# A change to a kernel

A Trainium2 kernel in Tile for eight cores. Each change is traced through the code before it is run; then its result is given, and at the end why.

## The inputs

From the reference program:

~~~python
D_MODEL = 1024
BATCH = 1
SEQ = 256
DEPTH = 1
D_MIX = D_MODEL
ATT_WIDTH = D_MIX // 2
RET_WIDTH = D_MIX - ATT_WIDTH
ATT_HEADS = 8
ATT_KV_HEADS = 2
ATT_HEAD_DIM = ATT_WIDTH // ATT_HEADS
IDX_HEADS = 4
IDX_DIM = 64
TOPK_MAX = 256
Q_BLOCK = 128
RET_HEADS = 4
RET_HEAD_DIM = RET_WIDTH // RET_HEADS
RET_CHUNK = 128
ROPE_BASE = 10000.0
N_BUCKETS = 32
MAX_DISTANCE = 128
N_EXPERTS = 32
TOP_K = 4
D_FF = D_MODEL
SWIGLU_ALPHA = 1.702
SWIGLU_LIMIT = 7.0
MOE_BLOCK = 256
LN_EPS = 1e-5
DN_ALPHA = (2 * DEPTH) ** 0.25
DN_BETA = (8 * DEPTH) ** -0.25
IN_SPLITS = (ATT_WIDTH, ATT_KV_HEADS * ATT_HEAD_DIM, ATT_KV_HEADS * ATT_HEAD_DIM,
             IDX_HEADS * IDX_DIM, IDX_DIM, IDX_HEADS,
             RET_WIDTH, RET_WIDTH, RET_WIDTH, RET_WIDTH)
D_IN = sum(IN_SPLITS)
kernel_name = "dsa_retention_hybrid_moe_deepnorm"
_drawn_inputs = setup_float32
def setup_float32(seed: int = 0) -> dict:
    key = jax.random.key(0)
    ks = jax.random.split(key, 20)
    f32 = jnp.float32
    D = D_MODEL
    nrm = lambda k, s: jax.random.normal(k, s, f32)
    col_scale = np.ones((D_IN,), np.float32)
    offs = np.concatenate([[0], np.cumsum(IN_SPLITS)])
    for j in (2, 8):
        col_scale[offs[j]:offs[j + 1]] = DN_BETA
    w_in = nrm(ks[3], (DEPTH, D, D_IN)) * D ** -0.5 * jnp.asarray(col_scale)
    return {
        "x": nrm(ks[0], (BATCH, SEQ, D)),
        "c": nrm(ks[1], (BATCH, D)),
        "rel_bias": nrm(ks[2], (N_BUCKETS, ATT_HEADS)) * 0.5,
        "w_ada": nrm(ks[4], (DEPTH, D, 6 * D)) * D ** -0.5 * 0.2,
        "b_ada": nrm(ks[5], (DEPTH, 6 * D)) * 0.01,
        "w_in": w_in,
        "ret_norm_g": 1.0 + 0.05 * nrm(ks[6], (DEPTH, RET_WIDTH)),
        "w_out": nrm(ks[7], (DEPTH, D_MIX, D)) * D_MIX ** -0.5 * DN_BETA,
        "ln1_g": 1.0 + 0.05 * nrm(ks[8], (DEPTH, D)),
        "ln1_b": 0.01 * nrm(ks[9], (DEPTH, D)),
        "w_router": nrm(ks[10], (DEPTH, D, N_EXPERTS)) * D ** -0.5,
        "b_router": 0.01 * nrm(ks[11], (DEPTH, N_EXPERTS)),
        "w_gate_up": nrm(ks[12], (DEPTH, N_EXPERTS, D, 2 * D_FF)) * D ** -0.5 * DN_BETA,
        "b_gate_up": 0.01 * nrm(ks[13], (DEPTH, N_EXPERTS, 2 * D_FF)),
        "w_down": nrm(ks[14], (DEPTH, N_EXPERTS, D_FF, D)) * D_FF ** -0.5 * DN_BETA,
        "b_down": 0.01 * nrm(ks[15], (DEPTH, N_EXPERTS, D)),
        "ln2_g": 1.0 + 0.05 * nrm(ks[16], (DEPTH, D)),
        "ln2_b": 0.01 * nrm(ks[17], (DEPTH, D)),
    }
def setup_float32(seed=0):
    import zlib
    import numpy as np
    out = dict(_drawn_inputs(seed))
    spreads = {}
    factors = {'b_ada': 4.021,
     'ret_norm_g': 4.169,
     'ln1_b': 4.172,
     'b_router': 7.644,
     'b_gate_up': 25.749,
     'b_down': 8.0,
     'ln2_b': 5.761,
     'rel_bias': 2.757}
    for name, (base, spread) in spreads.items():
        noise = np.random.default_rng([zlib.crc32(name.encode()), seed]).standard_normal(out[name].shape)
        drawn = base * np.exp(spread * noise) if base else spread * noise
        out[name] = __import__('jax').numpy.asarray(drawn.astype(out[name].dtype))
    for name, factor in factors.items():
        out[name] = (out[name] * factor).astype(out[name].dtype)
    return out
def setup_inputs():
    return {k: jnp.asarray(v).astype(jnp.bfloat16) for k, v in setup_float32(0).items()}
~~~

## The kernel

This version passes the check below. Parts that the changes do not touch are left out, as marked.

~~~python
# ... lines 1 to 4 stand in the diff
from concourse import bass, mybir
F32 = mybir.dt.float32
BF = mybir.dt.bfloat16
ACT = mybir.ActivationFunctionType
ALU = mybir.AluOpType
AXX = mybir.AxisListType.X
AX = ("core_a", "core_b", "hbm")
G8 = [list(range(8))]
NEG = -1.0e30
TAKEN = -3.0e38
ALPHA = 2.0 ** 0.25
# ... lines 16 to 21 stand in the diff
        "w_ada": (None, AX, None),
        "w_out": (None, None, AX),
        "w_gate_up": (None, AX, None, None),
        "b_gate_up": (None, AX, None),
        "w_down": (None, AX, None, None),
        "b_down": (None, AX, None),
    }
def _bucket(n):
    n = np.maximum(n, 0)
    nf = np.maximum(n, 1).astype(np.float32)
    large = 16 + (np.log(nf / np.float32(16)) / np.float32(math.log(128 / 16)) * np.float32(16)).astype(np.int32)
    return np.where(n < 16, n, np.minimum(large, 31))
def _constants():
    bf = ml_dtypes.bfloat16
    inv = 1.0 / (10000.0 ** (np.arange(0, 128, 2, dtype=np.float32) / 128))
    ang = np.arange(256, dtype=np.float32)[None, :] * inv[:, None]
    cos, sin = np.cos(ang), np.sin(ang)
    p = np.arange(128)
    m4 = 0.25 * (p[:, None] % 32 == p[None, :] % 32)
    su = np.zeros((128, 2, 32), np.float32)
    for u in range(2):
        su[p, u, 16 * u + p % 16] = 1.0
    wide = np.concatenate([np.concatenate([cos, cos]), np.concatenate([-sin, sin])], 1)
    hot = np.zeros((32, 512), np.float32)
    k = np.arange(256)
    hot[_bucket(255 - k), k] = 1.0
    q_of = p // 32
    q4 = np.zeros((8, 128), np.float32)
    q4[:4] = q_of[None, :] == np.arange(4)[:, None]
# ... lines 51 to 53 left out
    core, small = [], []
    for r in range(8):
# ... lines 56 to 59 left out
        dec = np.where(d >= 0, np.exp(np.maximum(d, 0) * math.log(g)), 0.0) * 128.0 ** -0.5
        dec = dec.reshape(2, 128, 128).transpose(1, 0, 2).reshape(128, 256)
        sel = np.zeros((128, 240), np.float32)
        sel[16 * r + np.arange(16), 112 + np.arange(16)] = 1.0
        core.append(np.concatenate([wide, dec, sel, m4, su.reshape(128, 64)], 1))
        sg = np.zeros((8, 128), np.float32)
        sg[r] = 1.0
        small.append(np.concatenate([q4, ind.reshape(8, 256), sg], 1))
    return hot.astype(bf), np.stack(core).astype(bf), np.stack(small).astype(bf)
class _Region:
    def __init__(self, pool, start, size):
        self.pool, self.at, self.end = pool, start, start + size
    def __call__(self, name, shape, dtype):
        n = int(np.prod(shape[1:])) * (4 if dtype == F32 else 2)
        t = self.pool.tile(list(shape), dtype, name=name, offset=self.at, tag=name)
        self.at += (n + 31) // 32 * 32
        assert self.at <= self.end, (name, self.at - self.end)
        return t
def kernel(tc, ins, outs):
    nc = tc.nc
    pid = nc.partition_id()
# ... lines 81 to 84 left out
    V, S, P, PE, SP = nc.vector, nc.scalar, nc.gpsimd, nc.tensor, nc.sync
    mm = PE.matmul
    with tc.sbuf_pool(name="sb", bufs=1) as pool, tc.psum_pool(name="ps", bufs=1) as pp, tc.tile_pool(name="dr", bufs=1, space=bass.MemoryType.DRAM) as dp:
        def at(name, shape, dtype, off):
            return pool.tile(list(shape), dtype, name=name, offset=off, tag=name)
        early = _Region(pool, 96 * KB, 32 * KB)
        mid = _Region(pool, 128 * KB, 16 * KB)
        late = _Region(pool, 144 * KB, 32 * KB)
        perm = _Region(pool, 176 * KB, 212800 - 176 * KB)
        def bank(tag, shape, dtype=F32, bufs=None):
            n = {"A": 2, "B": 4, "C": 2}[tag]
            return pp.tile(list(shape), dtype, name="ps" + tag, tag=tag, bufs=n)
        S.preload_act_table_set("natural_log_exp_and_others")
        stream = []
        def ld(out, in_, size):
            d = SP.dma_start(out=out, in_=in_)
            total = size
            for o, n in reversed(stream):
                total += n
                if total > 3 * 512 * KB:
                    tc.add_manual_dep(
                        d.ins, o.ins.name,
                        mybir.DependencyInfo(mybir.DependencyClass.Sync, mybir.DependencyReason.DATA), reason="pace")
                    break
            stream.append((d, size))
        c_col = perm("c_col", [128, 1], BF)
        wada = early("wada", [128, 6144], BF)
        x_sb = mid("x_sb", [128, 2, 1024], BF)
        vrow = mid("vrow", [128, 128], BF)
        relb = late("relb", [32, 8], BF)
        hot = late("hot", [32, 512], BF)
        ld(c_col[:], ins["c"].rearrange("o p -> p o"), 16 * KB)
        ld(wada[:, 0:2048], ins["w_ada"][0, :, 0:2048], 512 * KB)
        ld(vrow[16:64, :], ins["b_ada"].rearrange("o (k p) -> (o k) p", p=128), 16 * KB)
        ld(x_sb[:], ins["x"][0].rearrange("(u p) d -> p u d", p=128), 512 * KB)
        S.dma_start(out=relb[:], in_=ins["rel_bias"][:, :])
        S.dma_start(out=hot[:], in_=hot_d[:, :])
        S.dma_start(out=vrow[0:8, :], in_=ins["ln1_g"].rearrange("o (k p) -> (o k) p", p=128))
        S.dma_start(out=vrow[8:16, :], in_=ins["ln1_b"].rearrange("o (k p) -> (o k) p", p=128))
        S.dma_start(out=vrow[64:128, :], in_=ins["b_gate_up"].rearrange("o e (k p) -> (o e k) p", p=128))
        wi = early("wi", [128, 8, 324], BF)
        win = ins["w_in"][0]
        def load_cols(dst, lo, n):
            src = win[:, lo:lo + n] if isinstance(lo, int) else win[:, bass.ds(lo, n)]
            ld(dst, src.rearrange("(k p) c -> p k c", p=128), 2 * KB * max(n, 256))
        load_cols(wi[:], 768, 324)
        wqk = early("wqk", [128, 8, 128], BF)
        wtm = early("wtm", [128, 8, 196], BF)
        wqr = early("wqr", [128, 8, 128], BF)
        wkr = early("wkr", [128, 8, 128], BF)
        wgr = mid("wgr", [128, 8, 128], BF)
        kv = pid // 4
        hd = pid // 2
        half = pid % 2
        load_cols(wqk[:, :, 0:64], pid * 64, 64)
        load_cols(wqk[:, :, 64:128], kv * 64 + 512, 64)
        load_cols(wtm[:, :, 0:64], kv * 64 + 640, 64)
        load_cols(wkr[:], hd * 128 + 1604, 128)
        load_cols(wqr[:], hd * 128 + 1092, 128)
        load_cols(wtm[:, :, 68:196], hd * 128 + 2116, 128)
        load_cols(wgr[:], hd * 128 + 2628, 128)
        epack = early("epack", [128, 768], BF)
        wide, dec = epack[:, 0:512], epack[:, 512:768]
        ld(epack[:], core_d[bass.ds(pid, 1), :, 0:768].rearrange("o p f -> (o p) f"), 192 * KB)
        ld(wada[:, 2048:6144], ins["w_ada"][0, :, 2048:6144], 1024 * KB)
        xs = late("xs", [128, 2, 128], BF)
        woA = late("woA", [64, 8, 128], BF)
        woR = late("woR", [128, 4, 128], BF)
        wrt = late("wrt", [128, 8, 32], BF)
        brt = late("brt", [1, 32], BF)
        ppack = perm("ppack", [128, 432], BF)
        core, m4, su = ppack[:, 0:240], ppack[:, 240:368], ppack[:, 368:432]
        small = perm("small", [8, 512], BF)
# ... lines 158 to 174 stand in the diff
            gu[e] = at("gu%d" % e, [128, 8, 2048], BF, gu_off[e] * KB)
            src = ins["w_gate_up"][0, e].rearrange("(k p) f -> p k f", p=128)
            for i in range(8):
                ld(gu[e][:, i, :], src[:, i, :], 512 * KB)
        def load_dn(ea, eb):
            for e in (ea, eb):
                dn[e] = at("dn%d" % e, [128, 8, 1024], BF, dn_off[e] * KB)
            for i in range(4):
                for e in (ea, eb):
                    src = ins["w_down"][0, e].rearrange("(k p) f -> p k f", p=128)
                    ld(dn[e][:, :, 256 * i:256 * (i + 1)], src[:, :, 256 * i:256 * (i + 1)], 512 * KB)
# ... lines 186 to 200 stand in the diff
        ones = late("ones", [128, 128], BF)
# ... lines 202 to 230 stand in the diff
        V.tensor_scalar(out=sil[:, 0:1], in0=sil[:, 0:1], scalar1=1.0, scalar2=None, op0=ALU.add)
        V.reciprocal(out=sil[:, 1:2], in_=sil[:, 0:1])
# ... lines 233 to 269 stand in the diff
        for k in range(8):
            src = xT[k // 4][:, k % 4, :]
            if k % 2 == 0:
# ... lines 273 to 286 stand in the diff
        qiT = []
# ... lines 288 to 321 stand in the diff
        S.copy(out=qT[:], in_=ps[0:64, :])
        S.copy(out=kT[:], in_=ps[64:128, :])
        krT = late("krT", [128, 256], BF)
# ... lines 325 to 405 stand in the diff
        grows = perm("grows", [8, 2, 128], F32)
        ps = bank("C", [8, 2, 128])
        for i in range(2):
# ... lines 409 to 430 stand in the diff
            inc = cc.remote_dma_broadcast_einops(rF[:], rp[:].rearrange("p u f -> p (u f)"), remote_sem=recv, repeat="R p f -> S p R f")
            cc.wait_inc(recv, inc, acquire=[rF[:]])
# ... lines 433 to 438 stand in the diff
            for i in range(2):
# ... lines 440 to 446 stand in the diff
            src = zT[k // 4][:, k % 4, :]
            if k % 2 == 0:
                V.tensor_scalar(out=h2T[:, k, :], in0=src, scalar1=acol[:, k:k + 1], scalar2=bcol[:, k:k + 1], op0=ALU.mult, op1=ALU.add)
            else:
# ... lines 451 to 459 stand in the diff
        for u in range(2):
            for k in range(8):
                mm(lps[:, u, :], lhsT=h2T[:, k, u * 128:(u + 1) * 128], rhs=wrt[:, k, :], start=(k == 0), stop=False)
            mm(lps[:, u, :], lhsT=ones[0:1, :], rhs=brt[:], start=False, stop=True)
            V.tensor_copy(out=rw[:, u, 0:32], in_=lps[:, u, :])
            V.max(out=r8[:, u, :], in_=rw[:, u, 0:32])
            V.tensor_scalar(out=rz[:, u, 0:1], in0=r8[:, u, 0:1], scalar1=-1.0, scalar2=None, op0=ALU.mult)
            S.activation(out=rl[:, u, :], in_=rw[:, u, 0:32], func=ACT.Exp, bias=rz[:, u, 0:1], scale=1.0)
            V.memset(r8[:, u, 4:8], -2.0e30)
            V.match_replace(out=rw[:, u, :], in_to_replace=r8[:, u, :], in_values=rw[:, u, :], imm_value=TAKEN)
            V.tensor_scalar(out=sel[:, u, :], in0=rw[:, u, 0:32], scalar1=-2.0e38, scalar2=None, op0=ALU.is_lt)
            V.scalar_tensor_tensor(out=gate[:, u, :], in0=rl[:, u, :], scalar=1.0, in1=sel[:, u, :], op0=ALU.mult, op1=ALU.mult, accum_out=rz[:, u, 1:2])
            V.reciprocal(out=rz[:, u, 2:3], in_=rz[:, u, 1:2])
            V.tensor_scalar(out=gate[:, u, :], in0=gate[:, u, :], scalar1=rz[:, u, 2:3], scalar2=None, op0=ALU.mult)
        pos_ps = bank("C", [128, 2, 32])
        mm(pos_ps[:, 0, :], lhsT=upper[:], rhs=sel[:, 0, :], start=True, stop=True)
        mm(pos_ps[:, 1, :], lhsT=upper[:], rhs=sel[:, 1, :], start=True, stop=False)
        mm(pos_ps[:, 1, :], lhsT=ones[:], rhs=sel[:, 0, :], start=False, stop=True)
        mine = bass.ds(pid * 4, 4)
        place = perm("place", [128, 2, 4], F32)
        mg = perm("mg", [128, 2, 4], F32)
        V.tensor_scalar(out=place[:], in0=sel[:, :, mine], scalar1=-4096.0, scalar2=4096.0, op0=ALU.mult, op1=ALU.add)
        V.tensor_tensor(out=place[:], in0=place[:], in1=pos_ps[:, :, mine], op=ALU.add)
        V.tensor_copy(out=mg[:], in_=gate[:, :, mine])
        oh = late2("oh", [128, 2, 4, 64], BF)
        ohg = late2("ohg", [128, 2, 4, 64], BF)
        for u in range(2):
            V.tensor_tensor(out=oh[:, u], in0=iota[:].unsqueeze(1).to_broadcast([128, 4, 64]), in1=place[:, u, :].unsqueeze(2).to_broadcast([128, 4, 64]), op=ALU.is_equal)
        for u in range(2):
            P.tensor_tensor(out=ohg[:, u], in0=oh[:, u], in1=mg[:, u, :].unsqueeze(2).to_broadcast([128, 4, 64]), op=ALU.mult)
        xg = perm("xg", [128, 8, 256], BF)
        for b in range(4):
            ps = bank("B", [128, 2, 256])
            for j in range(2):
                k = 2 * b + j
                for u in range(2):
                    mm(ps[:, j, :], lhsT=z[:, u, k * 128:(k + 1) * 128], rhs=oh[:, u].rearrange("p e s -> p (e s)"), start=(u == 0), stop=(u == 1))
                if j == 0:
                    V.tensor_scalar(out=xg[:, k, :], in0=ps[:, j, :], scalar1=acol[:, k:k + 1], scalar2=bcol[:, k:k + 1], op0=ALU.mult, op1=ALU.add)
                else:
                    S.activation(out=xg[:, k, :], in_=ps[:, j, :], func=ACT.Identity, scale=acol[:, k:k + 1], bias=bcol[:, k:k + 1])
        pt = perm("pt", [128, 2, 2, 128], BF)
        ps = bank("C", [128, 2, 2, 128], BF)
        for pr in range(2):
            for u in range(2):
                PE.transpose(ps[:, pr, u, :], ohg[:, u, 2 * pr:2 * pr + 2, :].rearrange("p e s -> p (e s)"), ident[:])
        V.tensor_copy(out=pt[:], in_=ps[:])
        assert perm.at + 12 * KB <= 212800, perm.at + 12 * KB - 212800
# ... lines 508 to 511 left out
        def hidden(e, h):
            gp = bank("B", [128, 8, 64])
            up = bank("B", [128, 8, 64])
            for t, lo in ((gp, 0), (up, 8)):
                for f in range(8):
                    for k in range(8):
                        mm(t[:, f, :], lhsT=gu[e][:, k, (lo + f) * 128:(lo + f + 1) * 128], rhs=xg[:, k, e * 64:(e + 1) * 64], start=(k == 0), stop=(k == 7))
            w = [pool.tile([128, 8, 64], BF, name="w%d" % i, tag="w%d" % i, offset=perm.at + i * 2 * KB, bufs=2) for i in range(3)]
            ac = pool.tile([128, 8, 64], BF, name="ac", tag="ac%d" % h, offset=perm.at + (6 + h) * KB)
            bg = bgu[:, e * 16:e * 16 + 8].unsqueeze(2).to_broadcast([128, 8, 64])
            bu = bgu[:, e * 16 + 8:e * 16 + 16].unsqueeze(2).to_broadcast([128, 8, 64])
            V.tensor_tensor(out=w[0][:], in0=gp[:], in1=bg, op=ALU.add)
            V.tensor_scalar(out=w[0][:], in0=w[0][:], scalar1=7.0, scalar2=None, op0=ALU.min)
            S.activation(out=w[1][:], in_=w[0][:], func=ACT.Sigmoid, scale=1.702)
            V.tensor_tensor(out=w[2][:], in0=up[:], in1=bu, op=ALU.add)
# ... lines 527 to 545 left out
        ps = bank("C", [128, 256])
# ... lines 547 to 549 left out
        V.tensor_copy(out=x1[:], in_=ps[:])
        lnrow = tail("lnrow", [128, 2, 256], BF)
        for j in range(4):
            ps = bank("C", [128, 256])
            mm(ps[:], lhsT=small[0:4, 0:128], rhs=ln2r[:, j, :], start=True, stop=True)
            if j < 2:
                V.tensor_tensor(out=x1[:], in0=x1[:], in1=ps[:], op=ALU.mult if j == 0 else ALU.add)
            else:
                S.copy(out=lnrow[:, j - 2, :], in_=ps[:])
        pick = tail("pick", [8, 8, 128], F32)
        P.memset(pick[:], 1.0)
        P.affine_select(out=pick[:], in_=pick[:], pattern=[[1, 8], [0, 128]], compare_op=ALU.is_equal, fill=0.0, base=0, channel_multiplier=-1)
        gfb = tail("gfb", [128, 1024], F32)
        for n in range(2):
            ps = bank("A", [128, 4, 128])
            for k in range(4):
                mm(ps[:, k, :], lhsT=pick[:, 4 * n + k, :], rhs=grows[:, 1, :], start=True, stop=True)
            S.copy(out=gfb[:, n * 512:(n + 1) * 512], in_=ps[:].rearrange("p k f -> p (k f)"))
        m4f = tail("m4f", [128, 128], F32)
        P.tensor_copy(out=m4f[:], in_=m4)
        idf = tail("idf", [128, 128], F32)
        P.tensor_copy(out=idf[:], in_=ident[:])
# ... lines 572 to 575 left out
        for q in range(4):
            lo = 256 * q
            cps = bank("A", [128, 2, 256])
            for u in range(2):
                mm(cps[:, u, :], lhsT=pt[:, 0, u, :], rhs=y0[:, lo:lo + 256], start=(u == 0), stop=False, skip_group_check=True)
            yp = bank("B", [128, 256])
            down(yp[:], 1, acts, lo, 256)
            V.tensor_copy(out=y1[:, lo:lo + 256], in_=yp[:])
            for u in range(2):
                mm(cps[:, u, :], lhsT=pt[:, 1, u, :], rhs=y1[:, lo:lo + 256], start=False, stop=True, skip_group_check=True)
                V.tensor_tensor(out=ysb[:, q, u, :], in0=cps[:, u, :], in1=gfb[:, lo:lo + 256], op=ALU.mult)
        with tc.collective(replica_groups=G8, shared_outs=[ra[:]], sems=4) as cc:
            incs = []
            for q in range(4):
                incs.append(cc.remote_dma_broadcast_einops(
                    ra[:, q].rearrange("p u c -> p (u c)"), ysb[:, q].rearrange("p u c -> p (u c)"),
                    remote_sem=cc.sems[q], rearrange="R (S a) c -> S (R a) c"))
            for q in range(4):
                cc.wait_inc(cc.sems[q], incs[q], acquire=[ra[:, q]])
        r2 = bank("C", [128, 256])
        mm(r2[:], lhsT=idf[:], rhs=x1[:], start=True, stop=False, skip_group_check=True)
        for q in range(4):
            for u in range(2):
                mm(r2[32 * q:32 * q + 32, :], lhsT=su[:, 32 * u:32 * u + 32], rhs=ra[:, q, u, :], start=False, stop=(u == 1), skip_group_check=True)
        st = tail("fst", [128, 6], F32)
        mv = tail("fmv", [128, 2], F32)
        V.bn_stats(out=st[:], in_=r2[:])
        V.bn_aggr(out=mv[:], in_=st[:])
        V.scalar_tensor_tensor(out=mv[:, 1:2], in0=mv[:, 0:1], scalar=mv[:, 0:1], in1=mv[:, 1:2], op0=ALU.mult, op1=ALU.add)
        ps = bank("C", [128, 2])
        mm(ps[:], lhsT=m4f[:], rhs=mv[:], start=True, stop=True)
        fs = tail("fs", [128, 4], F32)
        V.tensor_copy(out=fs[:, 0:2], in_=ps[:])
        V.scalar_tensor_tensor(out=fs[:, 2:3], in0=fs[:, 0:1], scalar=fs[:, 0:1], in1=fs[:, 1:2], op0=ALU.mult, op1=ALU.subtract)
        S.activation(out=fs[:, 3:4], in_=fs[:, 2:3], func=ACT.Ln, bias=eps_t[:, 1:2], scale=-1.0)
        S.activation(out=fs[:, 3:4], in_=fs[:, 3:4], func=ACT.Exp, scale=-0.5)
        nm = tail("nm", [128, 256], F32)
        V.scalar_tensor_tensor(out=nm[:], in0=r2[:], scalar=fs[:, 0:1], in1=lnrow[:, 0, :], op0=ALU.subtract, op1=ALU.mult)
        ob = tail("ob", [128, 256], BF)
        V.scalar_tensor_tensor(out=ob[:], in0=nm[:], scalar=fs[:, 3:4], in1=lnrow[:, 1, :], op0=ALU.mult, op1=ALU.add)
        fin = tail("fin", [128, 4, 2, 256], BF)
        with tc.collective(replica_groups=G8, shared_outs=[fin[:]], sems=1) as cc:
            (recv,) = cc.sems
            inc = cc.remote_dma_broadcast_einops(fin[:].rearrange("p q u c -> p (q u c)"), ob[:], remote_sem=recv, repeat="R (b a) c -> S (R a) (b c)", sizes={"b": 8})
# ... lines 620 to 622 stand in the diff
~~~

## The check

Each version is built for the chip and then run in the instruction-level simulator with its race detector on. The run must end, and the outputs must be finite and agree with the reference within bounds. A version can fail by a data race, a semaphore race, a deadlock, NaN or inf, wrong values, a read of memory that it has not written, or a refusal by the build. The simulator fills memory that was never written with NaN and refuses most reads of bytes that still belong to an earlier tile. Tile gives a tile its slot at its first write; tiles of one tag take their slots in the order in which the code first writes them, while other ready work may be reordered; a deadlock over slots is found when the kernel is built. The race detector takes semaphore waits and drains, with what follows from them, as order. Queue order serves between TensorE's matmuls and transposes, except in the row-tile case below; on another engine it does not order a compute instruction's write after an earlier compute instruction's read, whatever the distance. It also counts as data races, when nothing orders them, two engines on one PSUM bank and 32-partition quadrant, reads included; two matmuls from different row tiles of one tiling mode into one bank and quadrant; and two Pool instructions in which different Q7 cores both read or both write the same 16 partitions, the cores being counted from each operand's start partition. A wait on an engine's compute instruction covers its earlier compute instructions. Most reads of SBUF or PSUM bytes last written under another tensor's name are refused, padding included.

## Change 1, to the kernel above

~~~diff
--- before.py
+++ after.py
@@ -1,4 +1,5 @@
 import math
+from contextlib import ExitStack
 import ml_dtypes
 import numpy as np
 import concourse.tile as tile
@@ -16,6 +17,7 @@
 EPS = 1e-5
 EPS_A = EPS / (ALPHA * ALPHA)
 KB = 1024
+ET = mybir.EngineType
 def input_shard_spec():
     return {
         "c": (None, AX),
@@ -158,17 +160,12 @@
         gn_col = perm("gn_col", [128, 1], BF)
         ln2r = perm("ln2r", [4, 4, 256], BF)
         bdn = perm("bdn", [4, 1024], BF)
-        P.dma_start(out=gn_col[:], in_=ins["ret_norm_g"][:, bass.ds(hd * 128, 128)].rearrange("o p -> p o"))
         ld(xs[:], ins["x"][0][:, bass.ds(pid * 128, 128)].rearrange("(u p) d -> p u d", p=128), 128 * KB)
         ld(woA[:], ins["w_out"][0, 0:512, :].rearrange("(r p) c -> p r c", p=64), 256 * KB)
         ld(woR[:], ins["w_out"][0, 512:1024, :].rearrange("(r p) c -> p r c", p=128), 256 * KB)
         ld(wrt[:], ins["w_router"][0].rearrange("(k p) e -> p k e", p=128), 128 * KB)
         ld(ppack[:], core_d[bass.ds(pid, 1), :, 768:1200].rearrange("o p f -> (o p) f"), 112 * KB)
         ld(small[:], small_d[bass.ds(pid, 1), :, :].rearrange("o p f -> (o p) f"), 8 * KB)
-        P.dma_start(out=brt[:], in_=ins["b_router"][:, :])
-        for j, nm in enumerate(("ln1_g", "ln1_b", "ln2_g", "ln2_b")):
-            P.dma_start(out=ln2r[:, j, :], in_=ins[nm].rearrange("o (q c) -> (o q) c", q=4))
-        P.dma_start(out=bdn[:], in_=ins["b_down"][0])
         gu_off, dn_off = (0, 48, 96, 144), (32, 80, 128, 32)
         gu, dn = [None] * 4, [None] * 4
         def load_gu(e):
@@ -186,15 +183,23 @@
         load_gu(0)
         load_gu(1)
         load_dn(0, 1)
+        order = ExitStack()
+        order.enter_context(tc.manual_schedule(engines={ET.PE, ET.DVE, ET.Activation, ET.Pool}))
         ident = perm("ident", [128, 128], BF)
         P.memset(ident[:], 1.0)
         P.affine_select(out=ident[:], in_=ident[:], pattern=[[1, 128]], compare_op=ALU.is_equal, fill=0.0, base=0, channel_multiplier=-1)
+        eps_t = perm("eps_t", [128, 3], F32)
+        P.memset(eps_t[:, 0:1], EPS)
+        P.memset(eps_t[:, 1:2], EPS_A)
+        P.memset(eps_t[:, 2:3], 1.0)
+        tab = late("tab", [128, 512], BF)
+        P.memset(tab[:, 256:512], NEG)
+        causal = late("causal", [128, 256], F32)
+        P.memset(causal[:], 0.0)
+        P.affine_select(out=causal[:, 128:256], in_=causal[:, 128:256], pattern=[[-1, 128]], compare_op=ALU.is_ge, fill=NEG, base=0, channel_multiplier=1)
         identf = late("identf", [128, 128], F32)
         P.memset(identf[:], 1.0)
         P.affine_select(out=identf[:], in_=identf[:], pattern=[[1, 128]], compare_op=ALU.is_equal, fill=0.0, base=0, channel_multiplier=-1)
-        causal = late("causal", [128, 256], F32)
-        P.memset(causal[:], 0.0)
-        P.affine_select(out=causal[:, 128:256], in_=causal[:, 128:256], pattern=[[-1, 128]], compare_op=ALU.is_ge, fill=NEG, base=0, channel_multiplier=1)
         upper = late("upper", [128, 128], BF)
         P.memset(upper[:], 1.0)
         P.affine_select(out=upper[:], in_=upper[:], pattern=[[1, 128]], compare_op=ALU.is_gt, fill=0.0, base=0, channel_multiplier=-1)
@@ -202,29 +207,11 @@
         P.memset(ones[:], 1.0)
         iota = perm("iota", [128, 64], F32)
         P.iota(iota[:], pattern=[[1, 64]], base=0, channel_multiplier=0, allow_small_or_imprecise_dtypes=True)
-        eps_t = perm("eps_t", [128, 3], F32)
-        P.memset(eps_t[:, 0:1], EPS)
-        P.memset(eps_t[:, 1:2], EPS_A)
-        P.memset(eps_t[:, 2:3], 1.0)
+        rw = late("rw", [128, 2, 40], F32)
+        P.memset(rw[:], -2.0e30)
         def rsqrt(out, var, which):
             S.activation(out=out, in_=var, func=ACT.Ln, bias=eps_t[:, which:which + 1], scale=1.0)
             S.activation(out=out, in_=out, func=ACT.Exp, scale=-0.5)
-        rb = late("rb", [32, 128], BF)
-        V.tensor_copy(out=rb[:], in_=relb[:, bass.ds(pid, 1)].to_broadcast([32, 128]))
-        ps = bank("C", [128, 512])
-        mm(ps[:], lhsT=rb[:], rhs=hot[:], start=True, stop=True)
-        tab = late("tab", [128, 512], BF)
-        P.memset(tab[:, 256:512], NEG)
-        S.copy(out=tab[:, 0:256], in_=ps[:, 0:256])
-        skew = dp.tile([129 * 512], BF, name="skew")
-        P.dma_start(out=skew[0:65536].rearrange("(p f) -> p f", f=512), in_=tab[:])
-        bias = []
-        for u in range(2):
-            n = 128 * (u + 1)
-            t = late("bias%d" % u, [128, n], BF)
-            o = 255 - 128 * u
-            P.dma_start(out=t[:], in_=skew[o:o + 128 * 511].rearrange("(p f) -> p f", f=511)[:, 0:n])
-            bias.append(t)
         sil = perm("sil", [128, 4], F32)
         sc2 = perm("sc2", [128, 2], BF)
         S.activation(out=sil[:, 0:1], in_=c_col[:], func=ACT.Exp, scale=-1.0)
@@ -233,37 +220,56 @@
         V.tensor_tensor(out=sil[:, 2:3], in0=sil[:, 1:2], in1=c_col[:], op=ALU.mult)
         V.tensor_copy(out=sc2[:, 0:1], in_=sil[:, 2:3])
         V.tensor_tensor(out=sc2[:, 1:2], in0=sil[:, 2:3], in1=sc2[:, 0:1], op=ALU.subtract)
-        vt = perm("vt", [128, 128], F32)
-        g1c, b1c, bada, bgu = vt[:, 0:8], vt[:, 8:16], vt[:, 16:64], vt[:, 64:128]
         mods = perm("mods", [128, 48], F32)
-        xT = []
-        def transposes():
-            for b in range(2):
-                t = bank("A", [128, 4, 256], BF)
-                for j in range(4):
-                    for u in range(2):
-                        PE.transpose(t[:, j, u * 128:(u + 1) * 128], x_sb[:, u, (4 * b + j) * 128:(4 * b + j + 1) * 128], ident[:])
-                xT.append(t)
-        def modulation(lo, n, nm):
+        def mod_partial(lo, n, nm):
             ps = bank("C", [128, n, 2])
             for j in range(n):
                 mm(ps[:, j, :], lhsT=wada[:, (lo + j) * 128:(lo + j + 1) * 128], rhs=sc2[:], start=True, stop=True)
             pay = late("pay" + nm, [128, n], F32)
-            V.tensor_reduce(out=pay[:], in_=ps[:], axis=AXX, op=ALU.add)
             got = late("got" + nm, [128, 8, n], F32)
-            if lo == 0:
-                transposes()
+            return ps, pay, got
+        def mod_exchange(pay, got):
             with tc.collective(replica_groups=G8, shared_outs=[got[:]], sems=1) as cc:
                 (recv,) = cc.sems
                 inc = cc.remote_dma_broadcast_einops(got[:], pay[:], remote_sem=recv, repeat="R p f -> S p R f")
                 cc.wait_inc(recv, inc, acquire=[got[:]])
-            if lo == 0:
-                vps = bank("C", [128, 128], BF)
-                PE.transpose(vps[:], vrow[:], ident[:])
-                V.tensor_copy(out=vt[:], in_=vps[:])
-            V.tensor_reduce(out=mods[:, lo:lo + n], in_=got[:].rearrange("p r j -> p j r"), axis=AXX, op=ALU.add)
-            V.tensor_tensor(out=mods[:, lo:lo + n], in0=mods[:, lo:lo + n], in1=bada[:, lo:lo + n], op=ALU.add)
-        modulation(0, 16, "a")
+        ps, payM, gotM = mod_partial(0, 16, "a")
+        V.tensor_reduce(out=payM[:], in_=ps[:], axis=AXX, op=ALU.add)
+        rb = late("rb", [32, 128], BF)
+        V.tensor_copy(out=rb[:], in_=relb[:, bass.ds(pid, 1)].to_broadcast([32, 128]))
+        ps = bank("C", [128, 512])
+        mm(ps[:], lhsT=rb[:], rhs=hot[:], start=True, stop=True)
+        S.copy(out=tab[:, 0:256], in_=ps[:, 0:256])
+        xT = []
+        for b in range(2):
+            t = bank("A", [128, 4, 256], BF)
+            for j in range(4):
+                for u in range(2):
+                    PE.transpose(t[:, j, u * 128:(u + 1) * 128], x_sb[:, u, (4 * b + j) * 128:(4 * b + j + 1) * 128], ident[:])
+            xT.append(t)
+        vt = perm("vt", [128, 128], F32)
+        vps = bank("C", [128, 128], BF)
+        PE.transpose(vps[:], vrow[:], ident[:])
+        V.tensor_copy(out=vt[:], in_=vps[:])
+        g1c, b1c, bada, bgu = vt[:, 0:8], vt[:, 8:16], vt[:, 16:64], vt[:, 64:128]
+        mod_exchange(payM, gotM)
+        skew = dp.tile([129 * 512], BF, name="skew")
+        P.dma_start(out=skew[0:65536].rearrange("(p f) -> p f", f=512), in_=tab[:])
+        P.tensor_copy(out=wtm[:, :, 64:68], in_=wi[:, :, 320:324])
+        bias = []
+        for u in range(2):
+            n = 128 * (u + 1)
+            t = late("bias%d" % u, [128, n], BF)
+            o = 255 - 128 * u
+            P.dma_start(out=t[:], in_=skew[o:o + 128 * 511].rearrange("(p f) -> p f", f=511)[:, 0:n])
+            bias.append(t)
+        P.dma_start(out=gn_col[:], in_=ins["ret_norm_g"][:, bass.ds(hd * 128, 128)].rearrange("o p -> p o"))
+        P.dma_start(out=brt[:], in_=ins["b_router"][:, :])
+        for j, nm in enumerate(("ln1_g", "ln1_b", "ln2_g", "ln2_b")):
+            P.dma_start(out=ln2r[:, j, :], in_=ins[nm].rearrange("o (q c) -> (o q) c", q=4))
+        P.dma_start(out=bdn[:], in_=ins["b_down"][0])
+        V.tensor_reduce(out=mods[:, 0:16], in_=gotM[:].rearrange("p r j -> p j r"), axis=AXX, op=ALU.add)
+        V.tensor_tensor(out=mods[:, 0:16], in0=mods[:, 0:16], in1=bada[:, 0:16], op=ALU.add)
         sca = perm("sca", [128, 8], F32)
         V.tensor_scalar(out=sca[:], in0=mods[:, 8:16], scalar1=1.0, scalar2=None, op0=ALU.add)
         hT = mid("hT", [128, 8, 256], BF)
@@ -273,14 +279,13 @@
                 V.tensor_scalar(out=hT[:, k, :], in0=src, scalar1=sca[:, k:k + 1], scalar2=mods[:, k:k + 1], op0=ALU.mult, op1=ALU.add)
             else:
                 S.activation(out=hT[:, k, :], in_=src, func=ACT.Identity, scale=sca[:, k:k + 1], bias=mods[:, k:k + 1])
-        def proj_t(parts):
-            ps = bank("B", [128, 256])
+        def proj_t(parts, tag="B"):
+            ps = bank(tag, [128, 256])
             for k in range(8):
                 for lo, w in parts:
                     n = w.shape[2]
                     mm(ps[lo:lo + n, :], lhsT=w[:, k, :], rhs=hT[:, k, :], start=(k == 0), stop=(k == 7), skip_group_check=True)
             return ps
-        P.tensor_copy(out=wtm[:, :, 64:68], in_=wi[:, :, 320:324])
         kiT = late("kiT", [128, 256], BF)
         ps = proj_t([(0, wi[:, :, 256:320]), (64, wi[:, :, 256:320])])
         S.copy(out=kiT[:], in_=ps[:])
@@ -288,34 +293,38 @@
         for b in range(2):
             ps = proj_t([(0, wi[:, :, b * 128:(b + 1) * 128])])
             t = late("qiT%d" % b, [128, 256], BF)
-            V.tensor_copy(out=t[:], in_=ps[:])
+            (V.tensor_copy if b == 0 else S.copy)(out=t[:], in_=ps[:])
             qiT.append(t)
         vtm = late("vtm", [128, 2, 64], BF)
         wcol = late("wcol", [128, 2, 4], F32)
-        vr = late("vr", [128, 2, 128], BF)
-        for u in range(2):
-            ps = bank("B", [128, 196])
+        for u in range(2):
+            ps = bank("C", [128, 68])
             for k in range(8):
-                mm(ps[:], lhsT=hT[:, k, u * 128:(u + 1) * 128], rhs=wtm[:, k, :], start=(k == 0), stop=(k == 7))
+                mm(ps[:], lhsT=hT[:, k, u * 128:(u + 1) * 128], rhs=wtm[:, k, 0:68], start=(k == 0), stop=(k == 7))
             V.tensor_copy(out=wcol[:, u, :], in_=ps[:, 64:68])
             S.copy(out=vtm[:, u, :], in_=ps[:, 0:64])
-            S.copy(out=vr[:, u, :], in_=ps[:, 68:196])
-        modulation(16, 32, "f")
-        acc = []
-        for u in range(2):
-            n = 128 * (u + 1)
-            a = late("acc%d" % u, [128, n], F32)
-            if u == 1:
-                late2 = _Region(pool, late.at, 4 * KB)
-            r = (mid if u == 0 else late)("relu%d" % u, [128, 4, n], F32)
-            for b in range(2):
-                ps = bank("C", [128, 2, n])
+        acc = [late("acc%d" % u, [128, 128 * (u + 1)], F32) for u in range(2)]
+        late2 = _Region(pool, late.at, 4 * KB)
+        rel = [mid("relu0", [128, 4, 128], F32), late("relu1", [128, 4, 256], F32)]
+        for b in range(2):
+            for u in (1, 0):
+                n = 128 * (u + 1)
+                ps = bank("B", [128, 2, n])
                 for j in range(2):
                     mm(ps[:, j, :], lhsT=qiT[b][64 * j:64 * j + 64, u * 128:(u + 1) * 128], rhs=kiT[64 * j:64 * j + 64, 0:n], start=True, stop=True)
-                    S.activation(out=r[:, 2 * b + j, :], in_=ps[:, j, :], func=ACT.Relu)
-            for j in range(4):
-                V.scalar_tensor_tensor(out=a[:], in0=r[:, j, :], scalar=wcol[:, u, j:j + 1], in1=(causal[:, 256 - n:256] if j == 0 else a[:]), op0=ALU.mult, op1=ALU.add)
-            acc.append(a)
+                for j in range(2):
+                    S.activation(out=rel[u][:, 2 * b + j, :], in_=ps[:, j, :], func=ACT.Relu)
+            for j in (2 * b, 2 * b + 1):
+                for u in (1, 0):
+                    n = 128 * (u + 1)
+                    V.scalar_tensor_tensor(out=acc[u][:], in0=rel[u][:, j, :], scalar=wcol[:, u, j:j + 1], in1=(causal[:, 256 - n:256] if j == 0 else acc[u][:]), op0=ALU.mult, op1=ALU.add)
+        m8 = [late("m8_%d" % u, [128, 8], F32) for u in range(2)]
+        def select(times):
+            for _ in range(times):
+                for u in (1, 0):
+                    V.max(out=m8[u][:], in_=acc[u][:])
+                for u in (1, 0):
+                    V.match_replace(out=acc[u][:], in_to_replace=m8[u][:], in_values=acc[u][:], imm_value=TAKEN)
         qT = late("qT", [64, 256], BF)
         kT = late("kT", [64, 256], BF)
         ps = proj_t([(0, wqk[:, :, 0:64]), (64, wqk[:, :, 64:128])])
@@ -325,81 +334,96 @@
         qrT = late("qrT", [128, 128], BF)
         tmp = [late("rt%d" % i, [128, 256], F32) for i in range(2)]
         own = bass.ds(half * 128, 128)
+        lg = [late("lg%d" % u, [128, 128 * (u + 1)], F32) for u in range(2)]
+        select(3)
         for w, dst, cut, n in ((wkr, krT, slice(0, 256), 256), (wqr, qrT, own, 128)):
             pa = proj_t([(0, w[:])])
             pb = proj_t([(0, w[:, :, 64:128]), (64, w[:, :, 0:64])])
-            V.tensor_tensor(out=tmp[0][:, 0:n], in0=pa[:, cut], in1=wide[:, 0:256][:, cut], op=ALU.mult)
-            V.tensor_tensor(out=tmp[1][:, 0:n], in0=pb[:, cut], in1=wide[:, 256:512][:, cut], op=ALU.mult)
+            S.copy(out=tmp[0][:, 0:n], in_=pa[:, cut])
+            S.copy(out=tmp[1][:, 0:n], in_=pb[:, cut])
+            P.tensor_tensor(out=tmp[0][:, 0:n], in0=tmp[0][:, 0:n], in1=wide[:, 0:256][:, cut], op=ALU.mult)
+            P.tensor_tensor(out=tmp[1][:, 0:n], in0=tmp[1][:, 0:n], in1=wide[:, 256:512][:, cut], op=ALU.mult)
             P.tensor_tensor(out=dst[:], in0=tmp[0][:, 0:n], in1=tmp[1][:, 0:n], op=ALU.add)
+            if n == 256:
+                for u in (1, 0):
+                    m = 128 * (u + 1)
+                    ps = bank("C", [128, m])
+                    mm(ps[:], lhsT=qT[:, u * 128:(u + 1) * 128], rhs=kT[:, 0:m], start=True, stop=True)
+                    S.activation(out=lg[u][:], in_=ps[:], func=ACT.Identity, scale=0.125)
+        for u in (1, 0):
+            P.tensor_tensor(out=lg[u][:], in0=lg[u][:], in1=bias[u][:], op=ALU.add)
+        select(2)
+        psF, payF, gotF = mod_partial(16, 32, "f")
+        V.tensor_reduce(out=payF[:], in_=psF[:], axis=AXX, op=ALU.add)
+        mod_exchange(payF, gotF)
+        vr = late("vr", [128, 2, 128], BF)
+        for u in range(2):
+            ps = bank("A", [128, 128])
+            for k in range(8):
+                mm(ps[:], lhsT=hT[:, k, u * 128:(u + 1) * 128], rhs=wtm[:, k, 68:196], start=(k == 0), stop=(k == 7))
+            S.copy(out=vr[:, u, :], in_=ps[:])
         pg = proj_t([(0, wgr[:])])
         sg = late("sg", [128, 2, 128], F32)
         S.activation(out=sg[:, 0, :], in_=pg[:, own], func=ACT.Exp, scale=-1.0)
         S.activation(out=sg[:, 1, :], in_=sg[:, 0, :], func=ACT.Ln, bias=eps_t[:, 2:3], scale=1.0)
         S.activation(out=sg[:, 1, :], in_=sg[:, 1, :], func=ACT.Exp, scale=-1.0)
-        V.scalar_tensor_tensor(out=sg[:, 0, :], in0=sg[:, 1, :], scalar=gn_col[:], in1=pg[:, own], op0=ALU.mult, op1=ALU.mult)
-        ps = bank("B", [128, 2, 128])
+        sT = bank("B", [128, 2, 128])
         for j in range(2):
-            mm(ps[:, j, :], lhsT=krT[:, j * 128:(j + 1) * 128], rhs=qrT[:], start=True, stop=True)
+            mm(sT[:, j, :], lhsT=krT[:, j * 128:(j + 1) * 128], rhs=qrT[:], start=True, stop=True)
+        select(3)
+        sm = [late("sm%d" % u, [128, 4], F32) for u in range(2)]
+        pbs = [late("pb%d" % u, [128, 128 * (u + 1)], BF) for u in range(2)]
+        for u in (1, 0):
+            V.tensor_scalar(out=acc[u][:], in0=acc[u][:], scalar1=-2.0e38, scalar2=NEG, op0=ALU.is_gt, op1=ALU.mult)
+            V.tensor_tensor(out=lg[u][:], in0=lg[u][:], in1=acc[u][:], op=ALU.add)
+            V.tensor_reduce(out=sm[u][:, 0:1], in_=lg[u][:], axis=AXX, op=ALU.max, negate=True)
+            S.activation(out=lg[u][:], in_=lg[u][:], func=ACT.Exp, bias=sm[u][:, 0:1], scale=1.0, accum_out=sm[u][:, 1:2])
         att = late("att", [128, 2, 128], BF)
-        V.tensor_tensor(out=att[:], in0=ps[:], in1=dec.rearrange("p (j i) -> p j i", j=2), op=ALU.mult)
-        ps = bank("B", [128, 128])
+        V.tensor_tensor(out=att[:], in0=sT[:], in1=dec.rearrange("p (j i) -> p j i", j=2), op=ALU.mult)
+        po = bank("B", [128, 128])
         for j in range(2):
-            mm(ps[:], lhsT=att[:, j, :], rhs=vr[:, j, :], start=(j == 0), stop=(j == 1))
+            mm(po[:], lhsT=att[:, j, :], rhs=vr[:, j, :], start=(j == 0), stop=(j == 1))
+        for u in (1, 0):
+            V.reciprocal(out=sm[u][:, 2:3], in_=sm[u][:, 1:2])
+            V.tensor_scalar(out=pbs[u][:], in0=lg[u][:], scalar1=sm[u][:, 2:3], scalar2=None, op0=ALU.mult)
         st = late("rst", [128, 6], F32)
         mv = late("rmv", [128, 4], F32)
-        V.bn_stats(out=st[:], in_=ps[:])
+        V.bn_stats(out=st[:], in_=po[:])
         V.bn_aggr(out=mv[:, 0:2], in_=st[:])
-        rsqrt(mv[:, 2:3], mv[:, 1:2], 0)
-        nrm = late("nrm", [128, 128], BF)
-        V.tensor_scalar(out=nrm[:], in0=ps[:], scalar1=mv[:, 0:1], scalar2=mv[:, 2:3], op0=ALU.subtract, op1=ALU.mult)
-        ps = bank("B", [128, 128], BF)
-        PE.transpose(ps[:], nrm[:], ident[:])
-        payR = late("payR", [128, 128], BF)
-        V.tensor_tensor(out=payR[:], in0=ps[:], in1=sg[:, 0, :], op=ALU.mult)
         payA = late("payA", [64, 256], BF)
-        for u in range(2):
-            n = 128 * (u + 1)
-            a = acc[u]
-            m8 = late("m8_%d" % u, [128, 8], F32)
-            for _ in range(8):
-                V.max(out=m8[:], in_=a[:])
-                V.match_replace(out=a[:], in_to_replace=m8[:], in_values=a[:], imm_value=TAKEN)
-            V.tensor_scalar(out=a[:], in0=a[:], scalar1=-2.0e38, scalar2=NEG, op0=ALU.is_gt, op1=ALU.mult)
-            ps = bank("B", [128, n])
-            mm(ps[:], lhsT=qT[:, u * 128:(u + 1) * 128], rhs=kT[:, 0:n], start=True, stop=True)
-            lg = late("lg%d" % u, [128, n], F32)
-            V.scalar_tensor_tensor(out=lg[:], in0=ps[:], scalar=0.125, in1=bias[u][:], op0=ALU.mult, op1=ALU.add)
-            V.tensor_tensor(out=lg[:], in0=lg[:], in1=a[:], op=ALU.add)
-            sm = late("sm%d" % u, [128, 4], F32)
-            V.tensor_reduce(out=sm[:, 0:1], in_=lg[:], axis=AXX, op=ALU.max, negate=True)
-            S.activation(out=lg[:], in_=lg[:], func=ACT.Exp, bias=sm[:, 0:1], scale=1.0, accum_out=sm[:, 1:2])
-            V.reciprocal(out=sm[:, 2:3], in_=sm[:, 1:2])
-            pb = late("pb%d" % u, [128, n], BF)
-            V.tensor_scalar(out=pb[:], in0=lg[:], scalar1=sm[:, 2:3], scalar2=None, op0=ALU.mult)
-            pt_ps = bank("B", [128, u + 1, 128], BF)
+        pTs = []
+        for u in (1, 0):
+            pt_ps = bank("B" if u else "C", [128, u + 1, 128], BF)
             for j in range(u + 1):
-                PE.transpose(pt_ps[:, j, :], pb[:, j * 128:(j + 1) * 128], ident[:])
+                PE.transpose(pt_ps[:, j, :], pbs[u][:, j * 128:(j + 1) * 128], ident[:])
             pT = late("pT%d" % u, [128, u + 1, 128], BF)
             S.copy(out=pT[:], in_=pt_ps[:])
-            po = bank("B", [64, 128])
+            pTs.append(pT)
+            if u:
+                rsqrt(mv[:, 2:3], mv[:, 1:2], 0)
+        nrm = late("nrm", [128, 128], BF)
+        V.tensor_scalar(out=nrm[:], in0=po[:], scalar1=mv[:, 0:1], scalar2=mv[:, 2:3], op0=ALU.subtract, op1=ALU.mult)
+        V.scalar_tensor_tensor(out=sg[:, 0, :], in0=sg[:, 1, :], scalar=gn_col[:], in1=pg[:, own], op0=ALU.mult, op1=ALU.mult)
+        pa = bank("C", [64, 256])
+        for u in (1, 0):
             for j in range(u + 1):
-                mm(po[:], lhsT=vtm[:, j, :], rhs=pT[:, j, :], start=(j == 0), stop=(j == u))
-            S.copy(out=payA[:, u * 128:(u + 1) * 128], in_=po[:])
+                mm(pa[:, u * 128:(u + 1) * 128], lhsT=vtm[:, j, :], rhs=pTs[1 - u][:, j, :], start=(j == 0), stop=(j == u))
+        S.copy(out=payA[:], in_=pa[:])
+        pr = bank("B", [128, 128], BF)
+        PE.transpose(pr[:], nrm[:], ident[:])
+        payR = late("payR", [128, 128], BF)
+        V.tensor_tensor(out=payR[:], in0=pr[:], in1=sg[:, 0, :], op=ALU.mult)
         mid2 = _Region(pool, 128 * KB, 16 * KB)
         agR = mid2("agR", [128, 8, 128], BF)
         agA = mid2("agA", [64, 8, 256], BF)
         with tc.collective(replica_groups=G8, shared_outs=[agR[:], agA[:]], sems=2) as cc:
             s0, s1 = cc.sems
+            i1 = cc.remote_dma_broadcast_einops(agA[:], payA[:], remote_sem=s1, repeat="R p f -> S p R f")
             i0 = cc.remote_dma_broadcast_einops(agR[:], payR[:], remote_sem=s0, repeat="R p f -> S p R f")
-            i1 = cc.remote_dma_broadcast_einops(agA[:], payA[:], remote_sem=s1, repeat="R p f -> S p R f")
+            cc.wait_inc(s1, i1, acquire=[agA[:]])
             cc.wait_inc(s0, i0, acquire=[agR[:]])
-            cc.wait_inc(s1, i1, acquire=[agA[:]])
-        acol = perm("acol", [128, 8], F32)
-        bcol = perm("bcol", [128, 8], F32)
-        V.tensor_scalar(out=acol[:], in0=mods[:, 32:40], scalar1=1.0, scalar2=None, op0=ALU.add)
-        V.tensor_tensor(out=bcol[:], in0=acol[:], in1=b1c, op=ALU.mult)
-        V.tensor_tensor(out=bcol[:], in0=bcol[:], in1=mods[:, 24:32], op=ALU.add)
-        V.tensor_tensor(out=acol[:], in0=acol[:], in1=g1c, op=ALU.mult)
+        V.tensor_reduce(out=mods[:, 16:48], in_=gotF[:].rearrange("p r j -> p j r"), axis=AXX, op=ALU.add)
+        V.tensor_tensor(out=mods[:, 16:48], in0=mods[:, 16:48], in1=bada[:, 16:48], op=ALU.add)
         gates = late("gates", [128, 16], F32)
         for i, lo in enumerate((16, 40)):
             V.tensor_scalar(out=gates[:, i * 8:i * 8 + 8], in0=mods[:, lo:lo + 8], scalar1=1.0, scalar2=1.0 / ALPHA, op0=ALU.add, op1=ALU.mult)
@@ -409,22 +433,28 @@
             PE.transpose(ps[:, i, :], gates[:, i * 8:i * 8 + 8], identf[:])
         V.tensor_copy(out=grows[:], in_=ps[:])
         smallf = late("smallf", [8, 128], F32)
-        P.tensor_copy(out=smallf[:], in_=small[:, 384:512])
+        V.tensor_copy(out=smallf[:], in_=small[:, 384:512])
         garow = late("garow", [128, 128], F32)
         ps = bank("C", [128, 128])
         mm(ps[:], lhsT=smallf[:], rhs=grows[:, 0, :], start=True, stop=True)
         V.tensor_copy(out=garow[:], in_=ps[:])
+        acol = perm("acol", [128, 8], F32)
+        bcol = perm("bcol", [128, 8], F32)
+        V.tensor_scalar(out=acol[:], in0=mods[:, 32:40], scalar1=1.0, scalar2=None, op0=ALU.add)
+        V.tensor_tensor(out=bcol[:], in0=acol[:], in1=b1c, op=ALU.mult)
+        V.tensor_tensor(out=bcol[:], in0=bcol[:], in1=mods[:, 24:32], op=ALU.add)
+        V.tensor_tensor(out=acol[:], in0=acol[:], in1=g1c, op=ALU.mult)
         ps = bank("B", [128, 2, 128])
         for u in range(2):
+            for h in range(8):
+                mm(ps[:, u, :], lhsT=agA[:, h, u * 128:(u + 1) * 128], rhs=woA[:, h, :], start=(h == 0), stop=False)
             for h in range(4):
-                mm(ps[:, u, :], lhsT=agR[:, 2 * h + u, :], rhs=woR[:, h, :], start=(h == 0), stop=False)
-            for h in range(8):
-                mm(ps[:, u, :], lhsT=agA[:, h, u * 128:(u + 1) * 128], rhs=woA[:, h, :], start=False, stop=(h == 7))
+                mm(ps[:, u, :], lhsT=agR[:, 2 * h + u, :], rhs=woR[:, h, :], start=False, stop=(h == 3))
         rp = late("rp", [128, 2, 128], BF)
         rt = tmp[0][:].rearrange("p (u f) -> p u f", u=2)
         for u in range(2):
             V.tensor_tensor(out=rt[:, u, :], in0=ps[:, u, :], in1=garow[:], op=ALU.mult)
-        V.tensor_tensor(out=rp[:], in0=rt, in1=xs[:], op=ALU.add)
+            V.tensor_tensor(out=rp[:, u, :], in0=rt[:, u, :], in1=xs[:, u, :], op=ALU.add)
         rF = mid2("rF", [128, 8, 256], BF)
         with tc.collective(replica_groups=G8, shared_outs=[rF[:]], sems=1) as cc:
             (recv,) = cc.sems
@@ -433,6 +463,7 @@
         z = perm("z", [128, 2, 1024], BF)
         h2T = mid2("h2T", [128, 8, 256], BF)
         zT = [bank("A", [128, 4, 256], BF) for _ in range(2)]
+        mvs = []
         for u in range(2):
             st = late("lst%d" % u, [128, 2, 6], F32)
             mv = late("lmv%d" % u, [128, 4], F32)
@@ -440,7 +471,15 @@
                 V.bn_stats(out=st[:, i, :], in_=rF[:, 4 * i:4 * i + 4, u * 128:(u + 1) * 128])
             V.bn_aggr(out=mv[:, 0:2], in_=st[:])
             rsqrt(mv[:, 2:3], mv[:, 1:2], 1)
-            V.tensor_scalar(out=z[:, u, :].rearrange("p (r f) -> p r f", r=8), in0=rF[:, :, u * 128:(u + 1) * 128], scalar1=mv[:, 0:1], scalar2=mv[:, 2:3], op0=ALU.subtract, op1=ALU.mult)
+            mvs.append(mv)
+            if u == 1:
+                V.tensor_scalar(out=mv[:, 3:4], in0=mv[:, 0:1], scalar1=mv[:, 2:3], scalar2=-1.0, op0=ALU.mult, op1=ALU.mult)
+                S.activation(out=z[:, 1, 0:512].rearrange("p (r f) -> p r f", r=4), in_=rF[:, 0:4, 128:256], func=ACT.Identity, scale=mv[:, 2:3], bias=mv[:, 3:4])
+        mv = mvs[0]
+        V.tensor_scalar(out=z[:, 0, :].rearrange("p (r f) -> p r f", r=8), in0=rF[:, :, 0:128], scalar1=mv[:, 0:1], scalar2=mv[:, 2:3], op0=ALU.subtract, op1=ALU.mult)
+        mv = mvs[1]
+        V.tensor_scalar(out=z[:, 1, 512:1024].rearrange("p (r f) -> p r f", r=4), in0=rF[:, 4:8, 128:256], scalar1=mv[:, 0:1], scalar2=mv[:, 2:3], op0=ALU.subtract, op1=ALU.mult)
+        for u in range(2):
             for k in range(8):
                 PE.transpose(zT[k // 4][:, k % 4, u * 128:(u + 1) * 128], z[:, u, k * 128:(k + 1) * 128], ident[:])
         for k in range(8):
@@ -451,9 +490,7 @@
                 S.activation(out=h2T[:, k, :], in_=src, func=ACT.Identity, scale=acol[:, k:k + 1], bias=bcol[:, k:k + 1])
         sel = late2("sel", [128, 2, 32], BF)
         gate = late2("gate", [128, 2, 32], F32)
-        rw = late2("rw", [128, 2, 40], F32)
         rl = late2("rl", [128, 2, 32], F32)
-        V.memset(rw[:], -2.0e30)
         r8 = late2("r8", [128, 2, 8], F32)
         rz = late2("rz", [128, 2, 4], F32)
         lps = bank("C", [128, 2, 32])
@@ -620,3 +657,4 @@
             cc.wait_inc(recv, inc, acquire=[fin[:]])
         for u in range(2):
             SP.dma_start(out=outs[0][0][u * 128:(u + 1) * 128, :].rearrange("p (q c) -> p q c", q=4), in_=fin[:, :, u, :])
+        order.close()
~~~

### Trace

1. The hunks, in order.
 - Import of `ExitStack`; `ET = mybir.EngineType`.
 - The `P.dma_start` loads of `gn_col`, `brt`, `ln2r` and `bdn` leave this spot for a later one.
 - `tc.manual_schedule` over PE, DVE, Activation and Pool opens, and `order.close()` ends it after the output DMAs.
 - `eps_t`, `tab`'s upper half, `causal` and `rw` are made early by Pool; `rw` moves from `late2` to `late`.
 - `modulation` splits into `mod_partial` (tag C) and `mod_exchange`; skew and bias DMAs, transposes (tag A) and `vt` are reordered.
 - `proj_t` gains a tag argument that defaults to B; one `qiT` copy goes to ACT.
 - The 196-column projection splits into 68 columns (tag C) and 128 columns (tag A).
 - The index-score loop uses tag B, and both matmuls now come before both Relu reads.
 - `select` interleaves the top-k rounds; rotary products move to Pool through ACT copies; `lg` goes through ACT and Pool.
 - Retention and attention tails are reordered; `pg`, `sT` and `po` live longer in tag B; `pa` is one [64,256] C tile.
 - Collective order agA, then agR; the `w_out` sums take agA first.
 - `smallf` goes to VectorE; `rp` is written per `u`; part of `z` goes to ACT; the memset of `rw` is removed later on.

2. Moved loads. `gn_col` is read at `scalar=gn_col[:]`, `brt` in the router, `ln2r` and `bdn` in the tail; each DMA precedes its reader in the code under the same tile name. `wtm[:, :, 64:68]` is written by `P.tensor_copy` before `rhs=wtm[:, k, 0:68]`. These close.

3. `rw`. Pool writes all 40 columns; later `V.tensor_copy(out=rw[:, u, 0:32]...)` overwrites 32 of them, leaving columns 32:40 at -2.0e30 for `match_replace`. This is the content that the deleted `V.memset` gave.

4. Space in `late`, limit 32768 bytes. Printed tiles up to `rw`: relb 32, hot 1024, xs 512, woA 2048, woR 1024, wrt 512, brt 64, tab 1024, causal 1024, identf 512, upper 256, ones 256, rw 320, together 8608. Up to `acc`: pay/got a 576, rb 256, bias 768, kiT 512, qiT 1024, vtm 256, wcol 32, acc 1536, giving 13568. Then relu1 4096, m8 64, qT and kT 1024, krT 512, qrT 256, rt 2048, lg 1536, pay/got f 1152, giving 24256. Then vr 512, sg 1024, sm 64, pb 768, att 512, rst and rmv 64, payA 512, pT 768, nrm 256, payR 256, gates 64, smallf 512, garow 512, rp 512, lst 128, lmv 64, giving 30784. That is 1984 bytes under. `late2` now holds about 2784 of 4096 bytes.

5. Slots under fixed order: can a tag run out with its release later in the code? Tag B has four slots. `pg` stays live until the `sg` product, `sT` until `att`, `po` until `nrm`. At `pt_ps` for u=1, `sT` has already been read by `att`, so pg, po and pt_ps make three. `pr` comes after `pg` and `po` have been read. In the rotary loop only `pa` and `pb` are open. Tag C: `psF` is reduced before the next C tile; pt_ps for u=0 and `pa` are two. Tag A: `xT` is consumed by `hT` before the `vr` projection. In each case the release precedes the need in program order, so no cycle shows.

6. Pool operands: can Pool meet PSUM? The rotary inputs are `tmp[0]`, `tmp[1]` and `wide`, and the logits are `lg` and `bias`, all SBUF; ACT does the copies out of PSUM. Legal. All start at partition 0, so each Q7 core keeps its own partitions.

7. The index-score loop, first trip b=0, u=1, n=256. `ps = bank("B", [128, 2, n])` is 2·256·4 = 2048 bytes, exactly one bank. The first loop issues j=0 with `lhsT=qiT[b][64 * j:64 * j + 64, ...]`, partitions 0:64, into `ps[:, 0, :]`; next j=1 with partitions 64:128 into `ps[:, 1, :]`. Contraction is 64 rows, so the row tiles start at 0 and 64. Both outputs cover partitions 0:128, that is, all four quadrants of the same bank.

8. Is anything ordering those two matmuls? In the old loop, `S.activation(out=r[:, 2 * b + j, :], in_=ps[:, j, :], ...)` stood between them: ACT read the bank after matmul j=0, and matmul j=1 had to be serialized after that read on the same bank of the same tile. That wait separated the row tiles. The new text puts the activations in a second `for j in range(2)`, so PE has j=0 and j=1 adjacent with no instruction of another engine between. Both read the same ready `qiT[b]` and `kiT`, so j=1 brings no new input wait. The slot wait sits at the first write, j=0.

9. Does PE queue order suffice? The Trainium skill's PSUM page states that different row tiles may not access one PSUM bank at the same time, that software must synchronize them, and that two such writes into one bank and quadrant raise a collision. The check names this pair as a data race and excludes it from TensorE queue order. Tile leaves two TensorE instructions on one tile to queue order only. Nothing closes the question.

10. Other trips. b=0, u=0: n=128, 1024 bytes, again one bank with row tiles 0 and 64. b=1, u=0, the last: the same shape. So all four pairs conflict. The fixed schedule holds PE to code order, so no other matmul falls between them.

11. Remaining places. `proj_t` with lo 0 and 64 varies the column tile only, with K=128. `pa` for u=1 and u=0 has K=128 throughout. agA products use rows 0:64 (K=64) and agR 128 rows: a different mode. The waits on s1 and s0 match i1 and i0. The `z` halves cover 0:512 and 512:1024 for u=1 and all of u=0 before the transposes.

12. Weighing: space, slots, semaphores and initialised bytes hold in the printed lines. The adjacent row-tile matmuls into one bank are certain in every schedule and come early in the run. The forecast is a data race reported at the j=0 and j=1 index-score matmuls.

Verdict before the run: it fails with a data race (chance of passing: 4 in 100).

### Result

The version failed with a data race.

~~~text
concourse.bass_interp.WorkerRaceCondition: Worker process crashed during simulation: 1 (exit code 1), 2 (exit code 1), 3 (exit code 1), 4 (exit code 1), 5 (exit code 1), 6 (exit code 1), 7 (exit code 1), 8 (exit code 1)
Worker 1 raised bass_rust.PsumBankConflict: PSUM bank conflict (core 0): PE WRITE(psB_371) and the earlier PE WRITE(psB_371) both use PSUM bank 5, partitions 0-31, and nothing orders them: the earlier instruction is PE instruction #166 and engine PE is only synchronized with PE instructions through #116. PSUM collision: two Tensor Engine matmuls from different row tiles (stationary operands at SBUF partitions 0 and 64, tiling mode 64x128) write the same PSUM bank quadrant (partitions 0-127 and 0-127) without ordering. The PE array runs different row tiles of one tiling mode concurrently; on tr [cut]
Prior Instruction I-372 :  PE Matmult wait:S[Activation_88]>=7 out=[dt.float32@psB_371_set:[[512, 128], [1, 256]]] in=[dt.bfloat16@kiT_302_set:[[256, 64], [1, 256]], dt.bfloat16@qiT0_330_set+128:[[256, 64], [1, 128]]] start_tensor_calc=True stop_tensor_calc=True tile_size=(64, 128) tile_position=(0, 0) ldweights=False  layer=timed_kernel
Current Instruction I-373 :  PE Matmult out=[dt.float32@psB_371_set+256:[[512, 128], [1, 256]]] in=[dt.bfloat16@kiT_302_set+16384:[[256, 64], [1, 256]], dt.bfloat16@qiT0_330_set+16512:[[256, 64], [1, 128]]] start_tensor_calc=True stop_tensor_calc=True tile_size=(64, 128) tile_position=(64, 0) ldweights=False  update:S[PE_88]+=2 layer=timed_kernel
Prior Instruction Traceback:
File "kernel.py", line 314, in kernel
mm(ps[:, j, :], lhsT=qiT[b][64 * j:64 * j + 64, u * 128:(u + 1) * 128], rhs=kiT[64 * j:64 * j + 64, 0:n], start=True, stop=True)
~~~

## Trying a fix

Steps 7 to 9 found it: I-372 and I-373 are the j=0 and j=1 writes to psB_371, bank 5, from SBUF partitions 0 and 64 in mode 64x128. Each j needs its own bank, which keeps both matmuls ahead of the Relu reads. No other printed matmul pair repeats this slip.

~~~diff
--- before.py
+++ after.py
@@ -310,9 +310,9 @@
             for u in (1, 0):
                 n = 128 * (u + 1)
-                ps = bank("B", [128, 2, n])
+                ps = [bank("B", [128, n]) for _ in range(2)]
                 for j in range(2):
-                    mm(ps[:, j, :], lhsT=qiT[b][64 * j:64 * j + 64, u * 128:(u + 1) * 128], rhs=kiT[64 * j:64 * j + 64, 0:n], start=True, stop=True)
+                    mm(ps[j][:], lhsT=qiT[b][64 * j:64 * j + 64, u * 128:(u + 1) * 128], rhs=kiT[64 * j:64 * j + 64, 0:n], start=True, stop=True)
                 for j in range(2):
-                    S.activation(out=rel[u][:, 2 * b + j, :], in_=ps[:, j, :], func=ACT.Relu)
+                    S.activation(out=rel[u][:, 2 * b + j, :], in_=ps[j][:], func=ACT.Relu)
             for j in (2 * b, 2 * b + 1):
                 for u in (1, 0):
~~~

Two live tiles of tag B never share a bank, so the row tiles at 0 and 64 write apart. Each trip takes two of four slots and fills at most 1024 bytes of each. A reused slot waits for the Relu that read it, and that Relu stands earlier in the fixed order, so no slot cycle arises. SBUF totals and values stay the same. The remaining risk is a later fault of the reordered tail that the first stop hid. Chance of passing: 83 in 100.

The patched version passed the check.

The run confirms the cause: with a bank for each j, the patched version passed, though it was not run on a chip. The patch cures the fault and adds no ordering between the two matmuls. It gives up room in tag B: four slots now hold two trips of the loop, not four. The forecast's "A reused slot waits for the Relu that read it" fits the third and fourth trips; the first two follow the projections' tiles and can wait only for the projection copies.

## Why change 1 failed

The rule that decides the case is in the message and on the Trainium skill's PSUM page: different row tiles may not access one bank at once, and software has to keep them apart. Before the change, ACT's Relu read of the bank between the two matmuls did so. That page reports error 1004, measured on trn2, at four or more fp32 columns per matmul; these write 128 or 256, so the fault is one of the chip too.

The trace in hindsight. The forecast of the trace was right, and for the real cause; steps 7 to 9 decided it.

The patched version leaves the SBUF layout and the moved loads as they were, so its run settles them in the simulator. The failing version was built and reached the simulator, so its slots did not deadlock; the patched version changes the tag B tiles, and it was built as well.

To carry over. When a change moves another engine's PSUM reads out from between matmuls, check the start partitions of their stationary operands: two matmuls from different row tiles of one tiling mode that write one bank and quadrant need a wait or an explicit drain between them, or can be given separate banks.
